# A change to a kernel

A Trainium2 kernel in raw Bass for eight cores. Each change is traced through the code before it is run; then its result is given, and at the end why.

## The inputs

From the reference program:

~~~python
D_MODEL = 1024
BATCH = 1
SEQ = 1024
DEPTH = 1
MIX_WIDTH = D_MODEL
GLA_WIDTH = MIX_WIDTH // 2
GLA_HEADS = 4
GLA_DV = GLA_WIDTH // GLA_HEADS
GLA_DK = GLA_DV // 2
GLA_GATE_RANK = 16
GLA_GATE_NORMALIZER = 16.0
GLA_CHUNK = 64
SB_WIDTH = MIX_WIDTH - GLA_WIDTH
SB_HEAD_DIM = 64
SB_HEADS = SB_WIDTH // SB_HEAD_DIM
SB_BLOCK = 128
MEM_LEN = 256
MEM_HEADS = 4
MEM_HEAD_DIM = D_MODEL // MEM_HEADS
D_FF = -(-8 * D_MODEL // (3 * 256)) * 256
RMS_EPS = 1e-6
GLA_QK_W = GLA_HEADS * GLA_DK
GLA_V_W = GLA_HEADS * GLA_DV
IN_SIZES = (GLA_QK_W, GLA_QK_W, GLA_V_W, GLA_V_W, GLA_GATE_RANK, SB_WIDTH, SB_WIDTH, SB_WIDTH)
D_IN = sum(IN_SIZES)
kernel_name = "hybrid_gla_stickbreaking_memxattn_swiglu"
_drawn_inputs = setup_inputs
def setup_inputs(seed: int = 0) -> dict:
    key = jax.random.key(seed)
    ks = jax.random.split(key, 24)
    f32 = jnp.float32
    def w(k, shape, fan_in):
        return jax.random.normal(k, (DEPTH,) + shape, f32) * (fan_in ** -0.5)
    def gain(k, n):
        return 1.0 + 0.01 * jax.random.normal(k, (DEPTH, n), f32)
    return {
        "x": jax.random.normal(ks[0], (BATCH, SEQ, D_MODEL), f32),
        "mem": jax.random.normal(ks[1], (BATCH, MEM_LEN, D_MODEL), f32),
        "mix_norm_w": gain(ks[2], D_MODEL),
        "w_in": w(ks[3], (D_MODEL, D_IN), D_MODEL),
        "w_gk_up": w(ks[4], (GLA_GATE_RANK, GLA_QK_W), GLA_GATE_RANK),
        "b_gk": 0.1 * jax.random.normal(ks[5], (DEPTH, GLA_QK_W), f32),
        "gla_norm_w": gain(ks[6], GLA_DV),
        "sb_norm_w": gain(ks[7], SB_HEAD_DIM),
        "w_out": w(ks[8], (MIX_WIDTH, D_MODEL), MIX_WIDTH),
        "xattn_norm_w": gain(ks[9], D_MODEL),
        "mem_norm_w": gain(ks[10], D_MODEL),
        "w_mq": w(ks[11], (D_MODEL, D_MODEL), D_MODEL),
        "w_mkv": w(ks[12], (D_MODEL, 2 * D_MODEL), D_MODEL),
        "mq_norm_w": gain(ks[13], MEM_HEAD_DIM),
        "mk_norm_w": gain(ks[14], MEM_HEAD_DIM),
        "w_mo": w(ks[15], (D_MODEL, D_MODEL), D_MODEL),
        "ffn_norm_w": gain(ks[16], D_MODEL),
        "w_gate_up": w(ks[17], (D_MODEL, 2 * D_FF), D_MODEL),
        "w_down": w(ks[18], (D_FF, D_MODEL), D_FF),
    }
def setup_inputs(seed=0):
    import zlib
    import numpy as np
    out = dict(_drawn_inputs(seed))
    spreads = {}
    factors = {'mix_norm_w': 4.708,
     'b_gk': 3.433,
     'gla_norm_w': 8.0,
     'sb_norm_w': 8.0,
     'xattn_norm_w': 8.0,
     'mem_norm_w': 8.0,
     'mq_norm_w': 8.0,
     'mk_norm_w': 8.0,
     'ffn_norm_w': 8.0}
    for name, (base, spread) in spreads.items():
        noise = np.random.default_rng([zlib.crc32(name.encode()), seed]).standard_normal(out[name].shape)
        drawn = base * np.exp(spread * noise) if base else spread * noise
        out[name] = __import__('jax').numpy.asarray(drawn.astype(out[name].dtype))
    for name, factor in factors.items():
        out[name] = (out[name] * factor).astype(out[name].dtype)
    return out
~~~

## The kernel

This version passes the check below. Parts that the changes do not touch are left out, as marked.

~~~python
from contextlib import ExitStack
import concourse.bass as bass
from concourse import mybir
ACT = mybir.ActivationFunctionType
ALU = mybir.AluOpType
AX = mybir.AxisListType
F32 = mybir.dt.float32
F32R = mybir.dt.float32r
BF16 = mybir.dt.bfloat16
CORES = 8
P = 128
SEQ = 1024
D = 1024
KT = D // P
TT = SEQ // P
HALF = 512
MEM = 256
DFF = 2816
# ... lines 19 to 26 left out
CHUNK = 256
NCH = DFF // CHUNK
# ... lines 29 to 33 left out
PANELS = [("vs", 4), ("gg", 4), ("qs", 4), ("qg", 2), ("vg", 4), ("ks", 4), ("mk0", 4), ("mk1", 4), ("mv0", 4),
          ("wo0", 4), ("wo1", 4), ("mq0", 4), ("mq1", 4), ("mv1", 4), ("mo0", 4), ("mo1", 4)]
for _c in range(NCH):
    PANELS.append((f"gu{_c}", 4))
    if _c >= 2:
        PANELS.append((f"dn{_c - 2}", 2))
PANELS += [(f"dn{NCH - 2}", 2), (f"dn{NCH - 1}", 2)]
def piece_table():
    first, n = {}, 0
    for name, count in PANELS:
        first[name] = n
        n += count
    return first, n
FIRST, PIECES = piece_table()
COUNT = dict(PANELS)
def piece_of(name, j):
    if name in ("gu0", "gu1"):
        return FIRST["gu0"] + j // 2 * 4 + (name == "gu1") * 2 + j % 2
    return FIRST[name] + j
# ... lines 53 to 56 left out
    for after, more in extensions:
# ... lines 58 to 61 left out
        before, s = min(f for f in free if f[1] not in only or p in only[f[1]])
# ... lines 63 to 72 left out
RAW_SLOT = slots(9, [(a, r) for a, r, _ in EXT], {13: WO0, 14: WO0, 19: MO, 20: MO})
HI_SLOT = slots(8, [(a, h) for a, _, h in EXT], {10: WO, 11: WO})
# ... lines 75 to 81 left out
HI_ON, LO_ON = split_engines()
HI_COUNT = [HI_ON[:p + 1].count(HI_ON[p]) for p in range(PIECES)]
LO_COUNT = [LO_ON[:p + 1].count(LO_ON[p]) for p in range(PIECES)]
OUT_PARTS = [(0, 0, HALF), (1, HALF, HALF + CHUNK), (1, HALF + CHUNK, 2 * HALF)]
GROUPS = [(f"kg{_t}", (7, 6, 0, 1, 2, 3, 4, 5)[_t]) for _t in range(TT)]
GROUPS += [("vs0", 7), ("vs1", 6), ("vs2", 0), ("lrT0", 4), ("lrT1", 5), ("rT", 2),
           ("gate00", 1), ("gate01", 4), ("gate10", 5), ("gate11", 7), ("vs3", 6), ("gg", 2), ("vs4", 0), ("vs5", 7),
           ("kT0", 0), ("kT1", 1), ("kT2", 3), ("kT3", 4), ("qs", 5), ("vs6", 6), ("qg", 2), ("vs7", 7),
           ("qsT", 5), ("qgT", 2), ("vg", 0), ("y0", 4), ("y1", 5), ("y2", 7), ("y3", 6)]
for _g in range(8):
    GROUPS.append((f"ks{_g}", (2, 3, 0, 4, 2, 3, 0, 1)[_g]))
    if _g == 2:
        GROUPS.append(("S", 1))
    if _g == 4:
        GROUPS += [("ga0", 5), ("ga1", 6)]
    if _g == 5:
        GROUPS += [("go0", 7), ("go1", 4)]
GROUPS += [(f"z{u}", (2, 0)[u % 2]) for u in range(UNITS)] + [(f"aT{u}", 3 + u % 2) for u in range(UNITS)]
GROUPS += [("o0", 1), ("o1", 5), ("osum0", 2)]
GROUPS += [(f"mem{g}", 6 + g % 2) for g in range(6)]
GROUPS += [("mixT0", 0), ("osum1", 0), ("wo0", 2), ("wo1", 3), ("x2T0", 0), ("kh0", 6), ("kh1", 7), ("kh2", 4), ("kh3", 5),
# ... lines 103 to 108 stand in the diff
        table[name] = (bank, had[bank])
        had[bank] += 1
    return table
BANK = bank_table()
def last_uses():
    ends = {"vs": f"vs{TT - 1}", "vg": "S", "ks": "ks7", "mk0": "mem1", "mk1": "mem3", "mv0": "mem5", "mv1": "mem7"}
    group, count, n = {}, {}, 0
    order = sorted((piece_of(name, j), name, j) for name, pieces in PANELS for j in range(pieces))
    order.sort(key=lambda piece: released(piece[0]))
    for p, name, j in order:
        if j == COUNT[name] - 1 and name[:2] != "dn":
            group[p] = ends.get(name, name)
        else:
            n += 1
            count[p] = n
    return group, count
USED_GROUP, USED_COUNT = last_uses()
class Steps:
    def __init__(self, eng, sem):
        self.eng, self.sem, self.done = eng, sem, 0
    def mark(self, ins):
        ins.then_inc(self.sem, 1)
        self.done += 1
        return self.done
    def settle(self, upto=None):
        self.eng.wait_ge(self.sem, upto or self.done)
def build(nc, io):
    with ExitStack() as ctx:
# ... lines 137 to 139 left out
        def sem(name):
            return ctx.enter_context(nc.semaphore(name))
        raw = [at(f"raw{s}", kb, [P, 1024]) for s, kb in enumerate(RAW_AT)]
        wlo = [at(f"wlo{s}", kb, [P, 1024], F32R) for s, kb in enumerate(RAW_AT)]
        whi = [at(f"whi{s}", kb, [P, 1024], F32R) for s, kb in enumerate(HI_AT)]
# ... lines 145 to 175 left out
        V = 172
# ... lines 177 to 181 left out
        xres = at("xres", V, [P, D])
# ... lines 183 to 199 left out
        hT = {"b": [at(f"hTb_{n}", X + 36 + 4 * i, [P, KT, P], F32R) for i, n in enumerate(("hi", "lo"))],
              "a": [at(f"hTa_{n}", X + 44 + 4 * i, [P, KT, P], F32R) for i, n in enumerate(("hi", "lo"))]}
        hT32 = {"b": at("hTb_32", X + 40, [P, KT, P])}
        att = [at(f"att{i}", X + 2 * i, [P, HALF]) for i in range(4)]
        brk = [at(f"brk{i}", X + 8 + 2 * i, [P, HALF]) for i in range(2)]
# ... lines 205 to 209 left out
        sgate = [at(f"sgate{i}", XN + 12 + i, [P, CHUNK]) for i in range(2)]
        hid = [at(f"hid{i}", XN + 14 + i, [P, CHUNK]) for i in range(2)]
        hidhi = [at(f"hidhi{i}", 188 + i, [P, 2, P], F32R) for i in range(2)]
        hidlo = [at(f"hidlo{i}", 190 + i, [P, 2, P], F32R) for i in range(2)]
# ... lines 214 to 230 left out
        ps_all = ctx.enter_context(nc.psum_tensor("ps_all", [P, 8, HALF], F32))
        def bank(name):
            return ps_all[:, BANK[name][0], :]
        bank_full = [sem(f"bank_full{b}") for b in range(8)]
        bank_free = [sem(f"bank_free{b}") for b in range(8)]
        raw_landed = [sem(f"raw_landed{s}") for s in range(len(RAW_AT))]
        hi_made = {e: sem(f"hi_made_{e}") for e in ("act", "dve")}
        lo_made = {e: sem(f"lo_made_{e}") for e in ("dve",)}
        w_used = sem("w_used")
        wcols_landed, wgu_landed, mem_landed = sem("wcols_landed"), sem("wgu_landed"), sem("mem_landed")
        xres_landed, out_landed = sem("xres_landed"), sem("out_landed")
        kgw_landed = [sem(f"kgw_landed{k}") for k in range(KT)]
        x_landed = [sem(f"x_landed{k}") for k in range(KT + 1)]
        xn_landed = [sem(f"xn_landed{s}") for s in range(4)]
        xn_squared, xn_used = sem("xn_squared"), sem("xn_used")
        ones_ready = sem("ones_ready")
        consts_ready, kgw_hi, kgw_lo, x_hi, x_lo = (sem(n) for n in ("consts_ready", "kgw_hi", "kgw_lo", "x_hi", "x_lo"))
        row_written, rb_landed = sem("row_written"), sem("rb_landed")
        rstd_ready, rstd8_ready, log_ready, sums_ready = (sem(n) for n in ("rstd_ready", "rstd8_ready", "log_ready", "sums_ready"))
        lr3_ready, wgu_hi, wgu_lo, decay_ready, own_keys = (sem(n) for n in ("lr3_ready", "wgu_hi", "wgu_lo", "decay_ready", "own_keys"))
        kt_made = sem("kt_made")
        kt_hi, xt_hi, xt_lo, y_hi, y_lo = (sem(n) for n in ("kt_hi", "xt_hi", "xt_lo", "y_hi", "y_lo"))
        gx_ready, ge_ready, gm_ready, gr_ready = (sem(n) for n in ("gx_ready", "ge_ready", "gm_ready", "gr_ready"))
        mem_hi, mem_lo, kcomb_ready, kr_ready, kn_ready = (sem(n) for n in ("mem_hi", "mem_lo", "kcomb_ready", "kr_ready", "kn_ready"))
        sb_brk, sb_att, sb_av = sem("sb_brk"), sem("sb_att"), sem("sb_av")
        blocks_ready, o_sq, o_r, o_hi, o_lo = (sem(n) for n in ("blocks_ready", "o_sq", "o_r", "o_hi", "o_lo"))
        hT_hi, hT_lo = sem("hT_hi"), sem("hT_lo")
        x2_sq, x2_ss, r2_ready = sem("x2_sq"), sem("x2_ss"), sem("r2_ready")
        q_sq, rq_arg, rq_ln, rq_ready, nb_ready, p_ready = (sem(n) for n in ("q_sq", "rq_arg", "rq_ln", "rq_ready", "nb_ready", "p_ready"))
        x3_sq, x3_ss, r3_ready = sem("x3_sq"), sem("x3_ss"), sem("r3_ready")
        f_gate, f_hi, out_ready = sem("f_gate"), sem("f_hi"), sem("out_ready")
        act_step, dve_step, pool_step = sem("act_step"), sem("dve_step"), sem("pool_step")
        def wait_full(eng, name):
            b, n = BANK[name]
            eng.wait_ge(bank_full[b], n + 1)
        def wait_evacuated(eng, name):
            b, n = BANK[name]
            eng.wait_ge(bank_free[b], n + 1)
        def wait_bank(eng, name):
            b, n = BANK[name]
            if n:
                eng.wait_ge(bank_free[b], n)
        def full(name):
            return bank_full[BANK[name][0]]
        def freed(name):
            return bank_free[BANK[name][0]]
        def w_hi_of(p):
            return whi[HI_SLOT[p][0]]
        def w_lo_of(p):
            return wlo[RAW_SLOT[p][0]]
        def landed(eng, p):
            s = RAW_SLOT[p][0]
            nth = sum(RAW_SLOT[q][0] == s for q in range(p + 1))
            eng.wait_ge(raw_landed[s], 16 * nth)
        def wait_used(eng, p):
            if p in USED_GROUP:
                wait_full(eng, USED_GROUP[p])
            else:
                eng.wait_ge(w_used, USED_COUNT[p])
# ... lines 290 to 294 left out
        def down_split_in(c):
            return {NCH - 2: [NCH - 3, NCH - 2], NCH - 1: [NCH - 1], NCH: []}.get(c, [c - 1])
# ... lines 297 to 299 left out
        def column_parts(k):
            return [slice(0, HALF), slice(HALF, SEQ)] if k == 0 else [slice(0, SEQ)]
        block = ctx.enter_context(nc.Block())
        @block.sync
        def _(sp):
# ... lines 305 to 322 left out
            for k in range(KT):
                for n, c in enumerate(column_parts(k)):
# ... lines 325 to 333 left out
            pieces(FIRST["gg"], 13)
# ... lines 335 to 348 left out
            sp.dma_start(xres[:], io["x_n"][0]).then_inc(xres_landed, 16)
            pieces(FIRST["mq0"] + len(early), PIECES)
            for i, (_, a, b) in enumerate(OUT_PARTS):
                sp.wait_ge(out_ready, i + 1)
                sp.dma_start(io["out"][:, a:b], xres[:, a:b]).then_inc(out_landed, 16)
            sp.wait_ge(out_landed, 16 * len(OUT_PARTS))
        @block.gpsimd
        def _(pool):
            st = Steps(pool, pool_step)
            pool.memset(ones[:], 1.0).then_inc(ones_ready, 1)
            for t, v in ((ident, 0.0), (gmask, 1.0), (negm, MASKED)):
                st.mark(pool.memset(t[:], v))
            st.settle()
# ... lines 362 to 364 left out
            st.mark(select(ident, ALU.not_equal, 1.0))
            st.mark(select(gmask, ALU.is_ge, 0.0))
            st.mark(select(negm, ALU.is_ge, 0.0))
            st.settle()
            st.mark(pool.tensor_copy(ident_b[:], ident[:]))
# ... lines 370 to 375 left out
        def _(pe):
            def three(dst, s_hi, s_lo, m_hi, m_lo, first, last):
                pe.matmul(dst, s_hi, m_hi, start=first, stop=False, skip_group_check=True)
                pe.matmul(dst, s_lo, m_hi, start=False, stop=False, skip_group_check=True)
                return pe.matmul(dst, s_hi, m_lo, start=False, stop=last, skip_group_check=True)
            def split_ready(p):
                pe.wait_ge(hi_made[HI_ON[p]], HI_COUNT[p])
                pe.wait_ge(lo_made[LO_ON[p]], LO_COUNT[p])
            def panel_k(name, k, per):
                p, w = piece_of(name, k // per), 1024 // per
                c = slice((k % per) * w, (k % per + 1) * w)
                return p, w_hi_of(p)[:, c], w_lo_of(p)[:, c]
            def token_group(name, group, dst, s_hi, s_lo, per=2, wait_k=None, last_use=True, ks_=range(KT)):
                for k in ks_:
# ... lines 390 to 392 left out
                    if k % per == 0:
                        split_ready(p)
                    if wait_k is not None:
                        wait_k(k)
                    ins = three(dst, s_hi(k), s_lo(k), m_hi, m_lo, k == 0, k == KT - 1)
                    if k == KT - 1:
                        ins.then_inc(full(group), 1)
                    elif last_use and k % per == per - 1:
                        ins.then_inc(w_used, 1)
            def transposes(group, srcs, wait=True):
                if wait:
                    wait_bank(pe, group)
                for j, src in enumerate(srcs):
                    n = src.shape[0]
                    ins = pe.transpose(bank(group)[0:src.shape[1], j * P:j * P + n], src, ident[0:n, 0:n])
                ins.then_inc(full(group), 1)
            pe.wait_ge(ones_ready, 1)
            for _ in range(WARM_UP):
                pe.matmul(bank("kg0")[:, 0:P], ones[:], ones[:], start=True, stop=True)
            def key_product(k, t, tokens, keys, first=False, last=False):
                ins = pe.matmul(bank(f"kg{t}")[:, 0:KG], tokens[:, k, t * P:(t + 1) * P], keys[:, k, :], start=first, stop=last,
                                skip_group_check=True)
                if last:
                    ins.then_inc(full(f"kg{t}"), 1)
            def key_products(k, tiles, part):
                pe.wait_ge(x_hi, part + 1)
                pe.wait_ge(kgw_hi, k + 1)
                for t in tiles:
                    key_product(k, t, xhi, kghi, first=k == 0)
# ... lines 422 to 436 left out
            for t in range(TT):
                key_product(k, t, xhi, kghi)
                key_product(k, t, xhi, kglo)
                key_product(k, t, xlo, kghi, last=True)
# ... lines 441 to 443 left out
            def value_products(t, ks_=range(KT)):
                tk = slice(t * P, (t + 1) * P)
                token_group("vs", f"vs{t}", bank(f"vs{t}"), lambda k: xhi[:, k, tk], lambda k: xlo[:, k, tk], last_use=t == TT - 1, ks_=ks_)
            def ranks_turned():
                pe.wait_ge(consts_ready, 1)
                pe.wait_ge(lr3_ready, 1)
                for hf in range(2):
# ... lines 451 to 453 left out
                    ins.then_inc(full(f"lrT{hf}"), 1)
            def norms_turned():
                pe.wait_ge(rstd_ready, 1)
                wait_bank(pe, "rT")
                pe.transpose(bank("rT")[0:TT, 0:P], rstd[:, 0:TT], ident[:]).then_inc(full("rT"), 1)
            def gates():
                pe.wait_ge(wgu_hi, 1)
                pe.wait_ge(wgu_lo, 1)
                for f in range(2):
                    for hf in range(2):
# ... lines 464 to 466 left out
                        pe.matmul(bank(g), wgu_split[:, f * P:(f + 1) * P], lrt[:, hf * HALF:(hf + 1) * HALF], start=True,
                                  stop=True).then_inc(full(g), 1)
# ... lines 469 to 480 left out
            own("gg", "gg")
# ... lines 482 to 489 left out
            transposes("qsT", [qtok[:, j * P:(j + 1) * P] for j in range(4)])
            wait_evacuated(pe, "qg")
            pe.wait_ge(own_keys, 1)
            transposes("qgT", [qtok[:, 512 + j * P:512 + (j + 1) * P] for j in range(2)] + [kgt[:, 0, j * P:(j + 1) * P] for j in range(2)])
            own("vg", "vg", last_use=False)
            def key_group(g, ks_=range(KT)):
                f, hf = g // 2, g % 2
                for k in ks_:
                    p, s_hi, s_lo = panel_k("ks", k, 2)
                    if k == 0:
                        wait_bank(pe, f"ks{g}")
                    if g == 0 and k % 2 == 0:
                        split_ready(p)
                    c, fc = slice(hf * HALF, (hf + 1) * HALF), slice(f * P, (f + 1) * P)
                    ins = three(bank(f"ks{g}"), s_hi[:, fc], s_lo[:, fc], xhi[:, k, c], xlo[:, k, c], k == 0, k == KT - 1)
                    if g == 7 and k % 2 and k < KT - 1:
                        ins.then_inc(w_used, 1)
                    if k == KT - 1:
                        ins.then_inc(full(f"ks{g}"), 1)
            for t in range(TT - 1):
                if t in (2, 4):
# ... lines 511 to 516 stand in the diff
                for k in range(KT):
                    y, kc = f"y{k // 2}", slice(k * P, (k + 1) * P)
                    if t == 0:
                        wait_bank(pe, y)
                    ins = three(bank(y)[:, (k % 2) * 256:(k % 2 + 1) * 256], xthi[t % 2][:, kc], xtlo[t % 2][:, kc], ktokhi[:, t, :],
                                ktoklo[:, t, :], t == 0 and k % 2 == 0, t == TT - 2)
                    if t == TT - 2 and k % 2:
# ... lines 524 to 530 stand in the diff
                    pe.wait_ge(y_hi, k // 2 + 1)
                    pe.wait_ge(y_lo, k // 2 + 1)
                p, m_hi, m_lo = panel_k("vg", k, 2)
                for pr in range(2):
                    c, fc = slice(pr * 256, (pr + 1) * 256), slice(pr * P, (pr + 1) * P)
                    ins = three(bank("S")[:, c], yhi[:, k, fc], ylo[:, k, fc], m_hi[:, c], m_lo[:, c], k == 0 and pr == 0, k == KT - 1)
                if k == KT - 1:
                    ins.then_inc(full("S"), 1)
                elif k % 2:
                    ins.then_inc(w_used, 1)
            def gla_scores(a, b):
                for n in range(a, b):
                    pr, sub = n // NSUB, n % NSUB
                    if n == 0:
                        pe.wait_ge(gm_ready, 1)
                        wait_bank(pe, "ga0")
                        wait_bank(pe, "ga1")
                    c = slice(pr * P + sub * SUB, pr * P + (sub + 1) * SUB)
                    for r in range(2):
                        rows = slice(64 * r, 64 * r + 64)
                        ins = pe.matmul(bank(f"ga{r}")[:, c], kx[rows, pr, sub, :], qx[rows, 0, pr, sub * SUB:(sub + 1) * SUB], start=True,
                                        stop=True)
                        if n == 2 * NSUB - 1:
                            ins.then_inc(full(f"ga{r}"), 1)
            def gla_outputs():
# ... lines 556 to 567 left out
                for pr in range(2):
                    for r in range(2):
                        rows = slice(64 * r, 64 * r + 64)
                        ins = pe.matmul(dst(r, pr), qx[rows, 1, pr, :], state[rows, pr, :], start=False, stop=True, skip_group_check=True)
                        if pr == 1:
                            ins.then_inc(full(f"go{r}"), 1)
            for g in range(3, 8):
                for k in range(KT):
                    key_group(g, [k])
# ... lines 577 to 580 left out
            def scores(d):
                pr, hf = d // 2, d % 2
                units, c = (2 * d, 2 * d + 1), slice(hf * HALF, (hf + 1) * HALF)
# ... lines 584 to 588 left out
                for r, u in enumerate(units):
                    rows = slice(SBD * r, SBD * r + SBD)
                    ins = pe.matmul(bank(f"z{u}"), qsT[rows, pr, :], ks[rows, pr, c], start=True, stop=hf == 1, skip_group_check=True)
                    if hf == 1:
                        ins.then_inc(full(f"z{u}"), 1)
                if hf == 0:
                    for u in units:
                        pe.matmul(bank(f"z{u}")[:, 0:P], ident_b[:], negm_b[:], start=False, stop=True,
                                  skip_group_check=True).then_inc(full(f"z{u}"), 1)
# ... lines 598 to 601 left out
            def values(d):
# ... lines 603 to 617 left out
                ins.then_inc(full(o) if d % 4 == 3 else sb_av, 1)
            def output_sums(n):
# ... lines 620 to 622 left out
                pe.matmul(bank(f"osum{n}")[:, 0:2 * P], ones[:], osq[:, 2 * P * n:2 * P * (n + 1)], start=True,
                          stop=True).then_inc(full(f"osum{n}"), 1)
            def memory_group(g, ks_=range(KT)):
                name = ("mk0", "mk1", "mv0", "mv1")[g // 2]
                tk = slice((g % 2) * P, (g % 2 + 1) * P)
# ... lines 628 to 677 left out
            transposes("x2T0", [xres[:, k * P:(k + 1) * P] for k in range(4)])
# ... lines 679 to 684 left out
            transposes("x2T1", [xres[:, k * P:(k + 1) * P] for k in range(4, 8)])
# ... lines 686 to 691 left out
            for n in range(2):
# ... lines 693 to 700 left out
                ins.then_inc(full(f"sc{n}"), 1)
            for n in range(2):
                memory_group(7, range(6 * n, 6 + 2 * n))
                pe.wait_ge(p_ready, n + 1)
                transposes(f"pT{n}", [prob[:, h, m * P:(m + 1) * P] for h in range(2 * n, 2 * n + 2) for m in range(2)])
            for n in range(2):
                for g in range(4 + 2 * n, 6 + 2 * n):
                    wait_evacuated(pe, f"mem{g}")
                wait_evacuated(pe, f"pT{n}")
                wait_bank(pe, f"ov{n}")
                for k in range(4 * n, 4 * n + 4):
                    for m in range(2):
                        ins = pe.matmul(bank(f"ov{n}")[:, (k % 4) * P:(k % 4 + 1) * P], vmem[:, m, k * P:(k + 1) * P],
                                        probt[:, 2 * (k // 2) + m, :], start=m == 0, stop=m == 1, skip_group_check=True)
                ins.then_inc(full(f"ov{n}"), 1)
            token_out("mo0", "ov", "a")
            token_out("mo1", "ov", "a", range(0, 4))
            wait_evacuated(pe, "mo0")
            transposes("x3T0", [xres[:, k * P:(k + 1) * P] for k in range(4)])
            token_out("mo1", "ov", "a", range(4, 8))
            def down(c):
# ... lines 722 to 739 stand in the diff
            token_out("gu1", "x3", "b", range(0, 4))
            for c in range(NCH + 2):
                if c < NCH:
                    token_out(f"gu{c}", "x3", "b", range(4 if c < 2 else 0, KT))
                if 1 <= c <= NCH:
                    wait_evacuated(pe, f"gu{c - 1}")
                    transposes(f"hT{c - 1}", [hid[(c - 1) % 2][:, f * P:(f + 1) * P] for f in range(2)])
                if c >= 2:
                    down(c - 2)
        @block.scalar
        def _(act):
            st = Steps(act, act_step)
            def high(name, first=0, count=None):
                for j in range(first, COUNT[name] if count is None else first + count):
                    p = piece_of(name, j)
                    if HI_ON[p] == "act":
                        landed(act, p)
                        may_write_hi(act, p)
                        act.activation(w_hi_of(p)[:], raw[RAW_SLOT[p][0]][:], ACT.Identity).then_inc(hi_made["act"], 1)
            def squares(a, b):
                for t in range(a, b):
                    act.wait_ge(xn_landed[t % 4], 16 * (t // 4 + 1))
                    act.activation(xn[t % 4][:], xn[t % 4][:], ACT.Square, accum_out=ssq[:, t:t + 1]).then_inc(xn_squared, 1)
            def inverse_root(dst, ln, src, scale, ready):
                st.mark(act.activation(ln, src, ACT.Ln, bias=EPS, scale=scale))
                st.settle()
# ... lines 766 to 768 left out
            for k in range(KT):
                for n, c in enumerate(column_parts(k)):
                    act.wait_ge(x_landed[k + KT * n], 16)
                    act.activation(xhi[:, k, c], xraw[:, k, c], ACT.Identity, scale=wcols[:, WC_MIX + k:WC_MIX + k + 1]).then_inc(x_hi, 1)
                    if n == 0:
                        act.wait_ge(kgw_landed[k], 16)
                        act.activation(kghi[:, k, :], kgraw[:, k, :], ACT.Identity).then_inc(kgw_hi, 1)
            act.wait_ge(wgu_landed, 16)
            act.activation(wgu_split[:], wgu[:], ACT.Identity).then_inc(wgu_hi, 1)
            high("vs")
            for t in range(1, TT, 2):
                wait_full(act, f"kg{t}")
                act.activation(lr[:, t, :], bank(f"kg{t}")[:, 256:KG], ACT.Copy)
                act.activation(kgt[:, t, :], bank(f"kg{t}")[:, 0:256], ACT.Copy).then_inc(freed(f"kg{t}"), 1)
            squares(0, TT)
            act.wait_ge(xn_squared, TT)
            inverse_root(rstd[:, 0:TT], lnv[:, 0:TT], ssq[:, 0:TT], 1.0 / D, rstd_ready)
            def value_tile(t):
                wait_full(act, f"vs{t}")
                act.activation(vs[:, t, :], bank(f"vs{t}"), ACT.Identity, scale=rstd[:, t:t + 1]).then_inc(freed(f"vs{t}"), 1)
            act.wait_ge(rstd_ready, 1)
            value_tile(0)
            value_tile(1)
            high("gg", 0, 2)
# ... lines 793 to 798 stand in the diff
                    wait_full(act, g)
                    act.activation(pre[:, f, hf * HALF:(hf + 1) * HALF], bank(g), ACT.Identity,
                                   bias=wcols[:, WC_BGK + f:WC_BGK + f + 1]).then_inc(freed(g), 1)
            wait_full(act, "rT")
# ... lines 803 to 815 stand in the diff
            act.dma_start(rb[:], rstd_row.rearrange("t p -> (t p)").unsqueeze(0).to_broadcast([P, SEQ])).then_inc(rb_landed, 16)
            value_tile(2)
            value_tile(3)
            high("qs", 0, 2)
            act.wait_ge(sums_ready, 1)
            act.activation(gt[:, :, 0:PRIOR], gt[:, :, 0:PRIOR], ACT.Exp, scale=1.0 / 16).then_inc(decay_ready, 1)
            value_tile(4)
            high("qs", 2)
            value_tile(5)
            for t in range(TT - 1):
                act.wait_ge(kt_made, t + 1)
                act.activation(ktokhi[:, t, :], kgt[:, t + 1, :], ACT.Identity).then_inc(kt_hi, 1)
            wait_full(act, "gg")
            act.activation(gout[:], bank("gg"), ACT.Silu, scale=rstd[:, 0:1]).then_inc(freed("gg"), 1)
            act.preload_act_table_set("natural_log_exp_and_others")
            high("qg")
            wait_full(act, "qs")
            act.wait_ge(rstd8_ready, 1)
            act.activation(qtok[:, 0:512], bank("qs"), ACT.Identity, scale=rstd8).then_inc(freed("qs"), 1)
            value_tile(6)
            wait_full(act, "qg")
# ... lines 837 to 843 left out
            high("vg")
# ... lines 845 to 849 left out
            high("ks")
# ... lines 851 to 860 left out
            high("mk0")
            for h in range(GH):
                wait_full(act, f"go{h % 2}")
                n = st.mark(act.activation(gsq[:, h, :], bank(f"go{h % 2}")[:, h // 2 * GDV:(h // 2 + 1) * GDV], ACT.Square,
                                           accum_out=gss[:, h:h + 1]))
            st.settle(n)
# ... lines 867 to 870 left out
            def memory_out(g):
                wait_full(act, f"mem{g}")
                dst = (kraw if g < 4 else vmem)[:, g % 2, (g // 2 % 2) * HALF:(g // 2 % 2 + 1) * HALF]
# ... lines 874 to 894 left out
            def key_squares(n):
                for g in (n, n + 2):
                    wait_evacuated(act, f"mem{g}")
                for h in range(4):
                    i = 4 * n + h
                    done = st.mark(act.activation(ksq[:, i, :], kraw[:, n, h * 256:(h + 1) * 256], ACT.Square, accum_out=kss[:, i:i + 1]))
# ... lines 901 to 906 left out
            def turned_high(which, n):
                buf, g, c = "a" if which in ("mix", "ov") else "b", turned_group(which, n), slice(4 * n, 4 * n + 4)
# ... lines 909 to 919 left out
            def outputs_root(n):
                c, g = slice(2 * P * n, 2 * P * (n + 1)), f"osum{n}"
# ... lines 922 to 930 left out
            for d in range(UNITS // 2):
# ... lines 932 to 938 left out
                if d < 2:
                    high("mk1", 2 * d, 2)
                if d == 2:
                    high("mv0", 2, 2)
                if d in (3, 4):
                    high("wo0", 2 * d - 6, 2)
                if d in (5, 6):
                    high("wo1", d - 5, 1)
# ... lines 947 to 952 left out
            st.settle(krs_due)
            inverse_root(krs, kln, kss, 1.0 / 256, kr_ready)
            outputs_root(0)
            high("wo1", 2, 1)
# ... lines 957 to 960 left out
            high("wo1", 3, 1)
# ... lines 962 to 968 left out
            high("mq0")
            def sum_of_squares(n, sums, squared):
                act.activation(osq[:], xres[:, n * HALF:(n + 1) * HALF], ACT.Square,
# ... lines 972 to 975 left out
            high("mq1", 0, 2)
# ... lines 977 to 980 left out
            high("mq1", 2)
            act.wait_ge(x2_ss, 1)
            inverse_root(r2, x2ln, x2s[:, 2:3], 1.0 / D, r2_ready)
            high("mv1")
# ... lines 985 to 999 left out
            high("mo0")
# ... lines 1001 to 1013 left out
            high("mo1", 0, 1)
            turned_high("ov", 0)
            turned_high("ov", 1)
            high("mo1", 1)
            high("gu0", 0, 2)
            high("gu1", 0, 1)
# ... lines 1020 to 1022 left out
            high("gu1", 1, 1)
            turned_high("x3", 0)
            high("gu0", 2)
# ... lines 1026 to 1028 left out
            high("gu1", 2, 1)
# ... lines 1030 to 1033 left out
            high("gu1", 3)
            high("gu2", 0, 1)
            act.wait_ge(r3_ready, 1)
            def gate(c):
# ... lines 1038 to 1040 left out
                act.activation(sgate[c % 2][:], bank(f"gu{c}")[:, 0:CHUNK], ACT.Silu, scale=r3).then_inc(f_gate, 1)
            def hidden_high(c):
                wait_full(act, f"hT{c}")
                if c >= 2:
                    wait_used(act, FIRST[f"dn{c - 2}"] + 1)
                act.activation(hidhi[c % 2][:].rearrange("p f t -> p (f t)"), bank(f"hT{c}")[:, 0:CHUNK], ACT.Identity).then_inc(f_hi, 1)
            gate(0)
            high("gu2", 1)
            for c in range(1, NCH + 1):
                if c < NCH:
                    gate(c)
                hidden_high(c - 1)
                for n in down_split_in(c):
                    high(f"dn{n}")
                if c + 2 < NCH:
                    high(f"gu{c + 2}")
        @block.vector
        def _(dve):
            st = Steps(dve, dve_step)
            def low(name, first=0, count=None):
                for j in range(first, COUNT[name] if count is None else first + count):
                    p = piece_of(name, j)
                    if HI_ON[p] == "dve":
                        landed(dve, p)
                        may_write_hi(dve, p)
                        dve.tensor_copy(w_hi_of(p)[:], raw[RAW_SLOT[p][0]][:]).then_inc(hi_made["dve"], 1)
                    if LO_ON[p] == "dve":
                        dve.wait_ge(hi_made[HI_ON[p]], HI_COUNT[p])
                        dve.tensor_tensor(w_lo_of(p)[:], raw[RAW_SLOT[p][0]][:], w_hi_of(p)[:].bitcast(F32),
                                          ALU.subtract).then_inc(lo_made["dve"], 1)
            dve.wait_ge(wcols_landed, 16)
            for k in range(KT):
                dve.wait_ge(kgw_hi, k + 1)
                dve.tensor_tensor(kglo[:, k, :], kgraw[:, k, :], kghi[:, k, :].bitcast(F32), ALU.subtract).then_inc(kgw_lo, 1)
                for n, c in enumerate(column_parts(k)):
# ... lines 1076 to 1079 left out
            lo_rows = slice(2 * RANK, 3 * RANK)
# ... lines 1081 to 1093 left out
            scaled = st.mark(dve.tensor_tensor(lrs[:], lr[:], rstd[:, 0:TT].unsqueeze(2).to_broadcast([P, TT, RANK]), ALU.mult))
            st.settle(scaled)
            st.mark(dve.tensor_copy(lr3[:, :, 2 * RANK:3 * RANK], lrs[:]))
            high_part = st.mark(dve.tensor_copy(lr3[:, :, 0:RANK], lrs[:]))
            st.settle(high_part)
# ... lines 1099 to 1101 left out
            st.mark(dve.tensor_tensor(rstd_sq, rstd[:, 0:TT], rstd[:, 0:TT], ALU.mult))
            dve.tensor_scalar(kgt[:, 0, :], kgt[:, 0, :], rstd[:, 0:1], None, ALU.mult).then_inc(own_keys, 1)
            low("gg")
            dve.wait_ge(log_ready, 1)
            st.mark(dve.scalar_tensor_tensor(out=pre[:], in0=pre[:], scalar=0.0, in1=gt[:], op0=ALU.min, op1=ALU.subtract))
            st.mark(dve.memset(csum[:, :, 0:1], 0.0))
            st.settle()
            st.mark(dve.memset(gt[:, :, 0:1], 0.0))
            for f in range(2):
                ins = dve.tensor_tensor_scan(out=gt[:, f, 1:PRIOR], data0=pre[:, f, P:SEQ - 1], data1=pre[:, f, P:SEQ - 1],
                                             initial=0.0, op0=ALU.add, op1=ALU.bypass)
            ins.then_inc(sums_ready, 1)
            for f in range(2):
                st.mark(dve.tensor_tensor_scan(out=csum[:, f, 1:P + 1], data0=pre[:, f, 0:P], data1=pre[:, f, 0:P], initial=0.0,
                                               op0=ALU.add, op1=ALU.bypass))
# ... lines 1117 to 1122 left out
            def decayed_low(t):
                wait_full(dve, "kT3")
                dve.wait_ge(kt_hi, t + 1)
                ins = dve.tensor_tensor(ktoklo[:, t, :], kgt[:, t + 1, :], ktokhi[:, t, :].bitcast(F32), ALU.subtract)
                if t % 2 or t == TT - 2:
                    ins.then_inc(freed(f"kT{t // 2}"), 1)
            st.settle()
# ... lines 1130 to 1148 left out
            def key_tile(g):
                f, c = g // 2, slice((g % 2) * HALF, (g % 2 + 1) * HALF)
# ... lines 1151 to 1168 left out
            for pr in range(2):
                for r in range(2):
                    rows = slice(64 * r, 64 * r + 64)
                    ins = dve.tensor_copy(state[rows, pr, :], bank("S")[rows, pr * 256 + r * P:pr * 256 + (r + 1) * P])
# ... lines 1173 to 1175 left out
            st.mark(dve.tensor_tensor(kx[:], cex.unsqueeze(2).to_broadcast([P, 2, NSUB, P]),
                                      ref.unsqueeze(3).to_broadcast([P, 2, NSUB, P]), ALU.subtract))
            st.mark(dve.tensor_tensor(qx[:, 0].rearrange("p a (s j) -> p a s j", j=SUB), ref.unsqueeze(3).to_broadcast([P, 2, NSUB, SUB]),
                                      cex.rearrange("p a (s j) -> p a s j", j=SUB), ALU.subtract))
            st.mark(dve.tensor_tensor(qx[:, 1], csum[:, :, P:P + 1].to_broadcast([P, 2, P]), cex, ALU.subtract))
            st.mark(dve.memset(qx[:, 2], 0.0))
            st.settle()
# ... lines 1183 to 1197 left out
            for h in (0, 2, 1, 3):
                g = gout[:, h * GDV:(h + 1) * GDV]
                ins = dve.scalar_tensor_tensor(out=g, in0=bank(f"go{h % 2}")[:, h // 2 * GDV:(h // 2 + 1) * GDV], scalar=grs[:, h:h + 1],
# ... lines 1201 to 1208 left out
            st.mark(dve.tensor_tensor(kcomb, wcols[:, WC_MQ:WC_MQ + 2], wcols[:, WC_MK:WC_MK + 2], ALU.mult))
            st.settle()
# ... lines 1211 to 1214 left out
            def break_weight(u):
                left = stick[u % 2][:, u // 2 % 2 * HALF:(u // 2 % 2 + 1) * HALF]
                st.settle(scanned[u])
                wait_evacuated(dve, f"z{u}")
                dve.tensor_tensor(att[u % 4][:], att[u % 4][:], left, ALU.mult).then_inc(sb_att, 1)
            for s in stick:
                st.mark(dve.memset(s[:, 0:1], 1.0))
            st.settle()
            def running_product(u):
                dve.wait_ge(sb_brk, u + 1)
                a, run = u // 2 % 2 * HALF, stick[u % 2]
                n = HALF - 1 if a else HALF
                before = run[:, a:a + 1] if a else 1.0
                scanned[u] = st.mark(dve.tensor_tensor_scan(out=run[:, a + 1:a + n + 1], data0=brk[u % 2][:, 0:n],
# ... lines 1229 to 1246 left out
            def turned_low(which, n):
                buf = "a" if which in ("mix", "ov") else "b"
                dve.wait_ge(hT_hi, HT_HALF[which] + n + 1)
                c = slice(4 * n, 4 * n + 4)
                dst, high_part = hT[buf][1][:, c, :], hT[buf][0][:, c, :].bitcast(F32)
                if buf == "a":
# ... lines 1253 to 1255 left out
                    if which == "mix":
                        ins = dve.scalar_tensor_tensor(out=dst, in0=src, scalar=wcols[:, WC_GLA:WC_GLA + 1], in1=high_part, op0=ALU.mult,
                                                       op1=ALU.subtract)
                    else:
                        ins = dve.tensor_tensor(dst, src, high_part, ALU.subtract)
# ... lines 1261 to 1263 left out
            def outputs_scaled(n):
                c = slice(2 * P * n, 2 * P * (n + 1))
                dve.wait_ge(o_r, n + 1)
                dve.tensor_tensor(ors[:, c], bank(f"o{n}")[:, 0:2 * P], ors[:, c], ALU.mult).then_inc(freed(f"o{n}"), 1)
            def outputs_low(n):
                k = slice(4 + 2 * n, 6 + 2 * n)
# ... lines 1270 to 1281 left out
            def residual(group, n):
                wait_full(dve, group)
                c = slice(n * HALF, (n + 1) * HALF)
                dve.tensor_tensor(xres[:, c], xres[:, c], bank(group), ALU.add).then_inc(freed(group), 1)
            def query_half(n):
                wait_full(dve, f"mq{n}")
                dve.tensor_copy(q_sb[:, n * HALF:(n + 1) * HALF], bank(f"mq{n}")).then_inc(freed(f"mq{n}"), 1)
# ... lines 1289 to 1300 left out
            dve.tensor_tensor(x2s[:, 2:3], x2s[:, 0:1], x2s[:, 1:2], ALU.add).then_inc(x2_ss, 1)
            low("mq1", 1)
            dve.wait_ge(r2_ready, 1)
            st.mark(dve.tensor_tensor(r2sq, r2, r2, ALU.mult))
# ... lines 1305 to 1309 left out
            st.settle()
# ... lines 1311 to 1315 left out
            for n in range(2):
                wait_full(dve, f"sc{n}")
                h = slice(2 * n, 2 * n + 2)
                st.mark(dve.tensor_reduce(mx[:, h], bank(f"sc{n}").rearrange("p (h m) -> p h m", h=2), AX.X, ALU.max))
                st.settle()
# ... lines 1321 to 1323 left out
            st.mark(dve.reciprocal(rden, den))
            st.settle()
            for n in range(2):
                h = slice(2 * n, 2 * n + 2)
# ... lines 1328 to 1341 left out
            dve.tensor_tensor(x3s[:, 2:3], x3s[:, 0:1], x3s[:, 1:2], ALU.add).then_inc(x3_ss, 1)
            low("gu0", 2, 1)
            turned_low("x3", 1)
            low("gu0", 3)
            low("gu1", 2)
            dve.wait_ge(r3_ready, 1)
            def hidden(c):
                dve.wait_ge(f_gate, c + 1)
                wait_full(dve, f"gu{c}")
                if c >= 2:
                    wait_full(dve, f"hT{c - 2}")
                dve.scalar_tensor_tensor(out=hid[c % 2][:], in0=bank(f"gu{c}")[:, CHUNK:2 * CHUNK], scalar=r3, in1=sgate[c % 2][:],
                                         op0=ALU.mult, op1=ALU.mult).then_inc(freed(f"gu{c}"), 1)
            def hidden_low(c):
                dve.wait_ge(f_hi, c + 1)
                dve.tensor_tensor(hidlo[c % 2][:].rearrange("p f t -> p (f t)"), bank(f"hT{c}")[:, 0:CHUNK],
                                  hidhi[c % 2][:].rearrange("p f t -> p (f t)").bitcast(F32), ALU.subtract).then_inc(freed(f"hT{c}"), 1)
            hidden(0)
            low("gu2")
            for c in range(1, NCH + 1):
                if c < NCH:
                    hidden(c)
                hidden_low(c - 1)
                for n in down_split_in(c):
# ... lines 1366 to 1375 stand in the diff
        return np.asarray(w)[0]
    def panel(w, col, width):
        per = 1024 // width
        w = w[:, col:col + width].reshape(KT // per, per, P, width)
        return w.transpose(0, 2, 1, 3).reshape(KT // per, P, 1024)
    w_in, w_gu, w_dn = rows(inputs["w_in"]), rows(inputs["w_gate_up"]), rows(inputs["w_down"])
    w_mkv = rows(inputs["w_mkv"])
    made = {"gg": panel(w_in, COL_GG, 512), "qs": panel(w_in, COL_QS, 512), "qg": panel(w_in, COL_QG, 256),
            "vs": panel(w_in, COL_VS, 512), "vg": panel(w_in, COL_VG, 512), "ks": panel(w_in, COL_KS, 512)}
    for n in range(2):
        made[f"mk{n}"] = panel(w_mkv, n * HALF, HALF)
        made[f"mv{n}"] = panel(w_mkv, D + n * HALF, HALF)
        made[f"wo{n}"] = panel(rows(inputs["w_out"]), n * HALF, HALF)
        made[f"mq{n}"] = panel(rows(inputs["w_mq"]), n * HALF, HALF)
        made[f"mo{n}"] = panel(rows(inputs["w_mo"]), n * HALF, HALF)
    for c in range(NCH):
        both = np.concatenate([w_gu[:, c * CHUNK:(c + 1) * CHUNK], w_gu[:, DFF + c * CHUNK:DFF + (c + 1) * CHUNK]], axis=1)
        made[f"gu{c}"] = panel(both, 0, 2 * CHUNK)
        made[f"dn{c}"] = w_dn[c * CHUNK:(c + 1) * CHUNK].reshape(2, P, D)
    order = sorted((piece_of(name, j), name, j) for name, count in PANELS for j in range(count))
    weights = np.stack([made[name][j] for _, name, j in order])
# ... lines 1397 to 1412 left out
    for core in range(CORES):
# ... lines 1414 to 1430 left out
~~~

## The check

Each version is built for the chip and then run in the instruction-level simulator with its race detector on. The run must end, and the outputs must be finite and agree with the reference within bounds. A version can fail by a data race, a semaphore race, a deadlock, NaN or inf, wrong values, a read of memory that it has not written, or a refusal by the build. The simulator fills memory that was never written with NaN and refuses most reads of bytes that still belong to an earlier tile. The race detector takes semaphore waits and drains, with what follows from them, as order. Queue order serves between TensorE's matmuls and transposes, except in the row-tile case below; on another engine it does not order a compute instruction's write after an earlier compute instruction's read, whatever the distance. It also counts as data races, when nothing orders them, two engines on one PSUM bank and 32-partition quadrant, reads included; two matmuls from different row tiles of one tiling mode into one bank and quadrant; and two Pool instructions in which different Q7 cores both read or both write the same 16 partitions, the cores being counted from each operand's start partition. A wait on an engine's compute instruction covers its earlier compute instructions. Most reads of SBUF or PSUM bytes last written under another tensor's name are refused, padding included.

## Change 1, to the kernel above

~~~diff
--- before.py
+++ after.py
@@ -103,6 +103,7 @@
            ("x2T1", 1), ("mq0", 2), ("mq1", 3), ("qT0", 6), ("mem6", 4), ("qT1", 7), ("sc0", 0), ("sc1", 1), ("mem7", 5),
            ("pT0", 2), ("pT1", 3), ("ov0", 6), ("ov1", 7), ("mo0", 2), ("mo1", 3), ("x3T0", 0), ("x3T1", 1)]
 GROUPS += [(f"gu{c}", 4 + c % 3) for c in range(NCH)] + [(f"hT{c}", c % 2) for c in range(NCH)] + [("dn0", 2), ("dn1", 3)]
+GROUPS += [("dl0", 7), ("dl1", 4), ("dl2", 6)]
 def bank_table():
     table, had = {}, [0] * 8
     for name, bank in GROUPS:
@@ -511,6 +512,8 @@
                     key_group(0, range(0, 5) if t == 2 else range(5, KT))
                 if t in (4, 6):
                     key_group(1, range(0, 3) if t == 4 else range(3, KT))
+                if t == 6:
+                    key_group(2, range(0, 2))
                 pe.wait_ge(xt_hi, t + 1)
                 pe.wait_ge(xt_lo, t + 1)
                 wait_evacuated(pe, f"kT{t // 2}")
@@ -524,7 +527,7 @@
                         ins.then_inc(full(y), 1)
                 if t < TT - 2:
                     ins.then_inc(xn_used, 1)
-            key_group(2)
+            key_group(2, range(2, KT))
             wait_bank(pe, "S")
             for k in range(KT):
                 if k % 2 == 0:
@@ -722,18 +725,27 @@
                 pe.wait_ge(f_hi, c + 1)
                 wait_evacuated(pe, f"hT{c}")
                 last = c == NCH - 1
-                for f, n in [(f, n) for n in range(2) for f in range(2)] if last else [(f, n) for f in range(2) for n in range(2)]:
+                if last:
+                    for i, (_, first, end) in enumerate(OUT_PARTS):
+                        wait_bank(pe, f"dl{i}")
+                        for f in range(2):
+                            p = piece_of(f"dn{c}", f)
+                            split_ready(p)
+                            ins = three(bank(f"dl{i}")[:, 0:end - first], hidhi[c % 2][:, f, :], hidlo[c % 2][:, f, :],
+                                        w_hi_of(p)[:, first:end], w_lo_of(p)[:, first:end], f == 0, f == 1)
+                        ins.then_inc(full(f"dl{i}"), 1)
+                    return
+                for f in range(2):
                     p = piece_of(f"dn{c}", f)
                     split_ready(p)
-                    if c == 0 and f == 0:
-                        wait_bank(pe, f"dn{n}")
-                    cc = slice(n * HALF, (n + 1) * HALF)
-                    ins = three(bank(f"dn{n}"), hidhi[c % 2][:, f, :], hidlo[c % 2][:, f, :], w_hi_of(p)[:, cc], w_lo_of(p)[:, cc],
-                                c == 0 and f == 0, last and f == 1)
-                    if last and f == 1:
-                        ins.then_inc(full(f"dn{n}"), 1)
-                    if not last and n == 1:
-                        ins.then_inc(w_used, 1)
+                    for n in range(2):
+                        if c == 0 and f == 0:
+                            wait_bank(pe, f"dn{n}")
+                        cc = slice(n * HALF, (n + 1) * HALF)
+                        ins = three(bank(f"dn{n}"), hidhi[c % 2][:, f, :], hidlo[c % 2][:, f, :], w_hi_of(p)[:, cc], w_lo_of(p)[:, cc],
+                                    c == 0 and f == 0, c == NCH - 2 and f == 1)
+                        if n == 1:
+                            ins.then_inc(w_used, 1)
             token_out("gu0", "x3", "b", range(0, 4))
             wait_evacuated(pe, "mo1")
             transposes("x3T1", [xres[:, k * P:(k + 1) * P] for k in range(4, 8)])
@@ -793,6 +805,7 @@
             for hf in range(2):
                 wait_full(act, f"lrT{hf}")
                 act.activation(lrt[:, hf * HALF:(hf + 1) * HALF], bank(f"lrT{hf}")[0:3 * RANK, :], ACT.Copy).then_inc(freed(f"lrT{hf}"), 1)
+            high("gg", 2, 1)
             for f in range(2):
                 for hf in range(2):
                     g = f"gate{f}{hf}"
@@ -803,13 +816,13 @@
             act.activation(rrow[:], bank("rT")[0:TT, 0:P], ACT.Copy).then_inc(freed("rT"), 1)
             wait_evacuated(act, "rT")
             act.dma_start(rstd_row, rrow[:]).then_inc(row_written, 16)
+            high("gg", 3)
             for f in range(2):
                 for hf in range(2):
                     wait_evacuated(act, f"gate{f}{hf}")
             st.mark(act.activation(gt[:], pre[:], ACT.Abs))
             st.settle()
             st.mark(act.activation(gt[:], gt[:], ACT.Exp, scale=-1.0))
-            high("gg", 2)
             st.settle()
             act.activation(gt[:], gt[:], ACT.Ln, bias=1.0).then_inc(log_ready, 1)
             act.wait_ge(row_written, 16)
@@ -1366,10 +1379,14 @@
                     low(f"dn{n}")
                 if c + 2 < NCH:
                     low(f"gu{c + 2}")
-            for n, a, b in OUT_PARTS:
-                wait_full(dve, f"dn{n}")
-                dve.tensor_tensor(xres[:, a:b], xres[:, a:b], bank(f"dn{n}")[:, a - n * HALF:b - n * HALF],
-                                  ALU.add).then_inc(out_ready, 1)
+            dve.wait_ge(w_used, USED_COUNT[piece_of(f"dn{NCH - 2}", 1)])
+            for n in range(2):
+                a = n * HALF
+                st.mark(dve.tensor_tensor(xres[:, a:a + HALF], xres[:, a:a + HALF], bank(f"dn{n}"), ALU.add))
+            st.settle()
+            for i, (_, a, b) in enumerate(OUT_PARTS):
+                wait_full(dve, f"dl{i}")
+                dve.tensor_tensor(xres[:, a:b], xres[:, a:b], bank(f"dl{i}")[:, 0:b - a], ALU.add).then_inc(out_ready, 1)
 def lay_out(inputs):
     import numpy as np
     def rows(w):
~~~

### Trace

1. Hunks in order.
   - GROUPS gains dl0 (bank 7), dl1 (bank 4) and dl2 (bank 6).
   - PE runs key group 2, k = 0..1, inside the y loop at t == 6.
   - The rest of group 2, k = 2..7, runs after the loop.
   - `down` sends the last chunk to dl0..dl2. Chunks 0..9 stay in dn0/dn1, with stop at chunk 9, f = 1.
   - ACT moves `high("gg", 2, 1)` before the gate evacuations and `high("gg", 3)` after the rrow DMA.
   - DVE's tail waits on w_used, adds dn0/dn1 into xres, settles, then adds dl0..dl2.

2. Bank ordinals. `bank_table` counts in list order, and the new names come last, so no older ordinal changes. Bank 4 ends with gu0, gu3, gu6, gu9, dl1. Bank 6 ends with gu2, gu5, gu8, dl2. The last earlier user of bank 7 is ov1. gu10 is in bank 5, hT10 in bank 0 and hT9 in bank 1, so none shares a bank with a dl group.

3. Does `wait_bank(pe, "dl1")` cover both readers of bank 4? ACT's `gate(9)` reads gu9 and increments f_gate. DVE's `hidden(9)` waits `f_gate` >= 10, reads, and increments freed(gu9). The wait for all earlier frees therefore covers both. dl2 works the same way with gu8. For dl0, ov1 must have been freed. The free is in unprinted lines of `turned_low`, which handles n = 0 and n = 1 in one body; ov0's free must exist, because gu2 needs it in bank 6. PE must also have passed the wait for ov1's own predecessors, so only ov1's increment is outstanding. Nothing printed treats n = 1 differently.

4. Last chunk, c = 10.
   - i = 0 covers columns 0:512, i = 1 covers 512:768, i = 2 covers 768:1024.
   - Widths 512, 256 and 256 fp32 each fit one 2 KiB bank.
   - Each i runs f = 0 with start=True on its first matmul, then f = 1, six matmuls in all.
   - `first_mm` clears only the bits of its own bank, so dn0/dn1 keep theirs.
   - Weights `w_hi_of(p)[:, first:end]` match output columns, since a dn piece is [128, 1024].
   - `full(dl_i)` is attached to the last of the six.

5. Chunks 0..9. For f = 0, then f = 1, n = 0 and n = 1 run, and w_used is incremented at n == 1. The old code did this too: two increments per chunk, none for c = 10. Only c == 0, f == 0 starts the banks. The wait_bank calls come at the same point. The early return skips no increment that existed before. full(dn0) and full(dn1) are no longer incremented, and their only printed waiter, the old DVE loop, is gone.

6. Is `USED_COUNT[piece_of("dn9", 1)]` reached, and only after chunk 9? All dn pieces enter the counted list. PE order at the end is gu10, hT9, down(8), hT10, down(9), down(10). Only dn10's two pieces should sort behind dn9's second, so the count is the total less two, which is the number PE ever increments. The sort key `released` is left out. PANELS also places dn9 and then dn10 last. All w_used increments come from PE, whose matmuls complete in order, so the value identifies one instruction, and the wait covers the n = 0 matmuls.

7. Could that wait deadlock? DVE reaches it after `hidden_low(10)`. `down(9)` needs f_hi >= 10, hT9 evacuated and dn9's splits. ACT makes the first in `hidden_high(9)`, DVE has done hidden_low(9), and `down_split_in(9)` gives [8, 9]. dn10's splits come at c = 10. `down(10)` needs f_hi 11 and hT10 evacuated, both supplied before the DVE tail. There is no cycle.

8. The xres accesses. The first two adds write 0:512 and 512:1024. Earlier readers are the x3 transposes on PE, covered by the w_used wait, and ACT's squares, which precede r3 and therefore f_gate. The second adds read what the first wrote; VectorE does not make a same-engine read-after-write safe, so order is needed. `st.settle()` waits for both marks. Each add takes one SBUF and one PSUM input, which is legal. SP waits out_ready i + 1, then copies a part that later adds leave alone: 0:512, 512:768, 768:1024.

9. While DVE reads banks 2 and 3, PE can only be writing banks 7, 4 and 6; hT10's transposes come before down(9). ACT has no read of 2 or 3 there. No collision arises. The new summation order only changes fp32 rounding.

10. Key group 2 at t = 6. `wait_bank(pe, "ks2")` concerns bank 0, whose users are kg2, vs2, vs4, kT0, vg, ks2. y0..y3 are in 4, 5, 7, 6, so the partial sum survives the t = 6 products. k = 0 starts it once; k = 2..7 resume with start=False, and k = 7 increments full. No bank 0 user comes between the halves. ks splits were awaited by group 0 at t = 2 and t = 4, and w_used is incremented only for g == 7.

11. Could vg's evacuation come after y's evacuation on its engine? Then PE would wait for bank 0 before finishing y, and nothing would free it. vg's product is finished before the loop. Its reader is in omitted lines. On ACT, `high("ks")` must precede the t = 2 key products wherever ACT makes a ks piece, so a y wait cannot precede it there. That leaves vg's place open. The printed lines show no cycle, but this is the weakest point.

12. ACT's gg move. Order on ACT stays gg0, gg1, gg2, gg3, then qs, so HI_COUNT still matches. Does gg2 wait on something behind the gates? Pieces 4..7 follow vs 0..3, within eight hi and nine raw slots. gg0 has already landed there, and gg2's DMA comes from the same `pieces` call. The body of `may_write_hi` is left out. lrT full implies lr3_ready, hence DVE past its token and key splits. gg3 follows all four gate fulls, so wgu_split is no longer being read.

13. DVE's `low("gg")` now finds its highs sooner, then waits log_ready. ACT's Ln needs no DVE low of gg or a later panel, so no loop forms. Between the first Exp and Ln, `st.settle()` remains, so gt is ordered. The gate waits before Abs remain too.

14. Weighing. No certain fault was found. The riskiest new access is the DVE read of dn0/dn1 without a full increment, closed by `dve.wait_ge(w_used, USED_COUNT[...])` on an ordered PE count. The residual risk is the early bank 0 wait, a deadlock if vg is evacuated late. The forecast is that the version passes.

Verdict before the run: it passes the check (chance of passing: 83 in 100).

### Result

The version passed the check. It also gave the right result on a Trainium2 chip.

## Why change 1 passed

A near version failed with a data race:

~~~text
PsumBankConflict: PSUM bank conflict (core 0): DVE READ(ps_all) and the earlier PE WRITE(ps_all) both use PSUM bank 3, partitions 0-31, and nothing orders them: the earlier instruction is PE instruction #1947 and engine DVE is only synchronized with PE instructions through #1941.
Prior Instruction I-3287 :  PE Matmult out=[dt.float32@ps_all_set+1792:[[4096, 128], [1, 256]]] in=[dt.float32r@wlo5_81_set+768:[[1024, 128], [1, 256]], dt.float32r@hidhi0_199_set+128:[[256, 128], [1, 128]]] start_tensor_calc=False stop_tensor_calc=True tile_size=(128, 128) tile_position=(0, 0)  update:S[bank_full3]++1
[cut]
~~~

From that version to this one (the hunks that bear on the fault; one other is left out):

~~~diff
--- before.py
+++ after.py
@@ -104,4 +104,5 @@
            ("pT0", 2), ("pT1", 3), ("ov0", 6), ("ov1", 7), ("mo0", 2), ("mo1", 3), ("x3T0", 0), ("x3T1", 1)]
 GROUPS += [(f"gu{c}", 4 + c % 3) for c in range(NCH)] + [(f"hT{c}", c % 2) for c in range(NCH)] + [("dn0", 2), ("dn1", 3)]
+GROUPS += [("dl0", 7), ("dl1", 4), ("dl2", 6)]
 def bank_table():
     table, had = {}, [0] * 8
@@ -725,26 +726,25 @@
                 wait_evacuated(pe, f"hT{c}")
                 last = c == NCH - 1
-                for f, n in [(f, n) for n in range(2) for f in range(2)] if last else [(f, n) for f in range(2) for n in range(2)]:
+                if last:
+                    for i, (_, first, end) in enumerate(OUT_PARTS):
+                        wait_bank(pe, f"dl{i}")
+                        for f in range(2):
+                            p = piece_of(f"dn{c}", f)
+                            split_ready(p)
+                            ins = three(bank(f"dl{i}")[:, 0:end - first], hidhi[c % 2][:, f, :], hidlo[c % 2][:, f, :],
+                                        w_hi_of(p)[:, first:end], w_lo_of(p)[:, first:end], f == 0, f == 1)
+                        ins.then_inc(full(f"dl{i}"), 1)
+                    return
+                for f in range(2):
                     p = piece_of(f"dn{c}", f)
                     split_ready(p)
-                    if c == 0 and f == 0:
-                        wait_bank(pe, f"dn{n}")
-                    if last and n == 1:
-                        continue
-                    cc = slice(n * HALF, (n + 1) * HALF)
-                    ins = three(bank(f"dn{n}"), hidhi[c % 2][:, f, :], hidlo[c % 2][:, f, :], w_hi_of(p)[:, cc], w_lo_of(p)[:, cc],
-                                c == 0 and f == 0, last and f == 1)
-                    if last and f == 1:
-                        ins.then_inc(full(f"dn{n}"), 1)
-                    if not last and n == 1:
-                        ins.then_inc(w_used, 1)
-                if last:
-                    for quarter in range(2):
-                        for f in range(2):
-                            p = piece_of(f"dn{c}", f)
-                            qc, cc = slice(quarter * CHUNK, (quarter + 1) * CHUNK), slice(HALF + quarter * CHUNK, HALF + (quarter + 1) * CHUNK)
-                            ins = three(bank("dn1")[:, qc], hidhi[c % 2][:, f, :], hidlo[c % 2][:, f, :], w_hi_of(p)[:, cc],
-                                        w_lo_of(p)[:, cc], False, f == 1)
-                        ins.then_inc(full("dn1") if quarter else dn_third_quarter, 1)
+                    for n in range(2):
+                        if c == 0 and f == 0:
+                            wait_bank(pe, f"dn{n}")
+                        cc = slice(n * HALF, (n + 1) * HALF)
+                        ins = three(bank(f"dn{n}"), hidhi[c % 2][:, f, :], hidlo[c % 2][:, f, :], w_hi_of(p)[:, cc], w_lo_of(p)[:, cc],
+                                    c == 0 and f == 0, c == NCH - 2 and f == 1)
+                        if n == 1:
+                            ins.then_inc(w_used, 1)
             token_out("gu0", "x3", "b", range(0, 4))
             wait_evacuated(pe, "mo1")
@@ -1380,11 +1380,12 @@
                 if c + 2 < NCH:
                     low(f"gu{c + 2}")
-            for i, (n, a, b) in enumerate(OUT_PARTS):
-                if i == 1:
-                    dve.wait_ge(dn_third_quarter, 1)
-                else:
-                    wait_full(dve, f"dn{n}")
-                dve.tensor_tensor(xres[:, a:b], xres[:, a:b], bank(f"dn{n}")[:, a - n * HALF:b - n * HALF],
-                                  ALU.add).then_inc(out_ready, 1)
+            dve.wait_ge(w_used, USED_COUNT[piece_of(f"dn{NCH - 2}", 1)])
+            for n in range(2):
+                a = n * HALF
+                st.mark(dve.tensor_tensor(xres[:, a:a + HALF], xres[:, a:a + HALF], bank(f"dn{n}"), ALU.add))
+            st.settle()
+            for i, (_, a, b) in enumerate(OUT_PARTS):
+                wait_full(dve, f"dl{i}")
+                dve.tensor_tensor(xres[:, a:b], xres[:, a:b], bank(f"dl{i}")[:, 0:b - a], ALU.add).then_inc(out_ready, 1)
 def lay_out(inputs):
     import numpy as np
~~~

The easiest place to break is the last down chunk, where DVE starts adding finished columns while PE still computes later ones. In the near version, quarters 0 and 1 of `dn1` shared bank 3. DVE passed `dve.wait_ge(dn_third_quarter, 1)` after quarter 0 while PE wrote quarter 1.

The message fits. PE #1947 writes at offset 1792 = 3 × 512 + 256 and updates `bank_full3`, so it is the last matmul of quarter 1. DVE is synchronized only through #1941, six matmuls earlier, which is likely the end of quarter 0. Disjoint columns do not help. The check counts two engines on one bank and 32-partition quadrant as a race, and the Trainium skill's PSUM page calls it a hardware error.

Here `GROUPS += [("dl0", 7), ("dl1", 4), ("dl2", 6)]` gives each output part its own bank, and `ins.then_inc(full(f"dl{i}"), 1)` marks it after its last matmul. DVE reads bank 4 while PE may write only bank 6.

The groups `dn0` and `dn1`, in banks 2 and 3, have no full increment any more. `dve.wait_ge(w_used, USED_COUNT[piece_of(f"dn{NCH - 2}", 1)])` covers their last write, because PE completes matmuls in order and `down(10)` touches neither bank. `st.settle()` orders the second adds to `xres` after the first.

The trace in hindsight. The forecast was right. Steps 6 and 9 decided it: the `w_used` count ends dn0 and dn1, after which PE writes only banks 7, 4 and 6. Step 9 asked only about DVE reading banks 2 and 3. The same question for DVE on `dl0` or `dl1` while PE writes the next part was not put, though the banks and the increment in steps 1 and 4 answer it; that is the near version's fault.

Steps 3, 6, 11 and 12 rested partly on left-out lines: the free of `ov1`, the sort by `released`, the place of vg's evacuation, and the slots with `may_write_hi`. The pass settles step 11's deadlock doubt and shows that the other three raise no fault in this version. The chip run also gave the right result.

To carry over. When a PSUM result is split so that another engine can read the first part early, check that the parts lie in different banks or 32-partition quadrants, since disjoint columns of one bank and quadrant still collide. When a group's full increment is removed, check that the replacement count is reached only after that bank's last matmul.
